# A change to a kernel

A Trainium2 kernel in raw Bass. Each change is traced through the code before it is run; then its result is given, and at the end why.

## The inputs

From the reference program:

~~~python
D_MODEL = 1024
BATCH = 1
SEQ = 512
DEPTH = 1
DEC_BATCH = 8
DEC_SEQ = 16
PAST_LEN = 256
CHUNK = 64
Q_BLOCK = 128
ROPE_THETA = 10000.0
EPS = 1e-6
RET_HEADS = 4
RET_DK = D_MODEL // RET_HEADS
RET_DV = 2 * RET_DK
RET_W_QK = RET_HEADS * RET_DK
RET_W_V = RET_HEADS * RET_DV
DIFF_HEADS = 8
DIFF_DH = D_MODEL // (2 * DIFF_HEADS)
DIFF_DV = 2 * DIFF_DH
DIFF_W_QK = DIFF_HEADS * 2 * DIFF_DH
DIFF_W_V = DIFF_HEADS * DIFF_DV
N_BRANCHES = 2
IN_COLS = 2 * RET_W_QK + 2 * RET_W_V + 2 * DIFF_W_QK + DIFF_W_V + N_BRANCHES * D_MODEL
N_GROUPS = 4
EXPERTS_PER_GROUP = 4
N_EXPERTS = N_GROUPS * EXPERTS_PER_GROUP
TOP_K = 2
D_EXPERT = 512
kernel_name = 'hybrid_retention_diffattn_hmoe_stream_step'
~~~

The reference program's inputs, by name, type and shape:

~~~text
x_prompt: float32 [1, 512, 1024]
x_sample: float32 [8, 16, 1024]
c_prompt: float32 [1, 1024]
c_sample: float32 [8, 1024]
cache_diff_k: float32 [1, 8, 256, 8, 128]
cache_diff_v: float32 [1, 8, 256, 8, 128]
state_ret: float32 [1, 8, 4, 256, 512]
w_ada: float32 [1, 1024, 6144]
b_ada: float32 [1, 6144]
norm1_g: float32 [1, 1024]
w_in: float32 [1, 1024, 11264]
diff_qnorm_g: float32 [1, 64]
diff_knorm_g: float32 [1, 64]
diff_lambda_q1: float32 [1, 64]
diff_lambda_k1: float32 [1, 64]
diff_lambda_q2: float32 [1, 64]
diff_lambda_k2: float32 [1, 64]
diff_subln_g: float32 [1, 128]
w_br_ret: float32 [1, 2048, 1024]
w_br_diff: float32 [1, 1024, 1024]
w_out: float32 [1, 1024, 1024]
norm2_g: float32 [1, 1024]
w_group: float32 [1, 1024, 4]
b_group: float32 [1, 4]
w_expert_router: float32 [1, 1024, 16]
b_expert: float32 [1, 16]
w1: float32 [1, 16, 1024, 512]
w3: float32 [1, 16, 1024, 512]
w2: float32 [1, 16, 512, 1024]
~~~

## The kernel

This version passes the check below. Parts that the changes do not touch are left out, as marked.

~~~python
import math
from contextlib import ExitStack
from typing import NamedTuple
import numpy as np
import concourse.bass as bass
from concourse import mybir
F32 = mybir.dt.float32
F32R = mybir.dt.float32r
I32 = mybir.dt.int32
BF16 = mybir.dt.bfloat16
ALU = mybir.AluOpType
ACT = mybir.ActivationFunctionType
AX = mybir.AxisListType.X
P = 128
D_MODEL = 1024
SEQ = 512
DEC_B = 8
DEC_L = 16
# ... lines 19 to 21 left out
NT = (SEQ + DEC_B * DEC_L) // P
NP_T = SEQ // P
KT = D_MODEL // P
RH, RDK, RDV = 4, 256, 512
DH, DDH, DDV = 8, 64, 128
# ... lines 27 to 48 left out
class Links:
    def __init__(self, eng, sem, base=0):
        self.eng, self.sem, self.base, self.n = eng, sem, base, 0
# ... lines 52 to 54 left out
    def sync(self):
        self.eng.wait_ge(self.sem, self.base + self.n)
# ... lines 57 to 96 left out
        before = [0] * NT
# ... lines 98 to 105 left out
def retention_order():
    pieces, banks, jobs = [], [], []
    five, four = range(NT), range(NP_T)
    ada = iter(range(16))
    def unit():
        u = next(ada)
# ... lines 112 to 134 left out
def phase_r(nc, io, K):
    NU = 16
    UW = W // 2
    UN = 2 * DEC_B
    NH = P // 32
    scoff = [0, 512, 896, 1152, 1280]
    o = retention_order()
    with ExitStack() as ctx:
        sem = lambda name: K.semaphore("r_" + name)
        many = lambda name, n: [sem(f"{name}{i}") for i in range(n)]
        raw, lo, hi = K.ring
        S = nc.alloc_sbuf_tensor_at("r_S", [P, 8, RDV], F32, offset=K.wts_at + 32768)
        ada_raw = [nc.alloc_sbuf_tensor_at("a_raw0", [P, KT, W], F32, offset=K.wts_at + 32768)]
        sb = Map(nc, K.phase_base, K.sbuf_end)
        K.acc_ret = sb("acc_ret", [P, NT, D_MODEL], F32)
        K.after_acc_ret = sb.at
# ... lines 151 to 168 left out
        uraw = sb("r_ada_raw", [P, KT, UW], F32)
# ... lines 170 to 172 left out
        mod = sb("r_mod", [P, 2, UW], F32)
# ... lines 174 to 178 left out
        st = sb("r_st", [P, 5, 8], F32)
        MR = 9 * 4 * D_MODEL // W
        parts = nc.alloc_sbuf_tensor_at("r_mod_parts", [P, NH, W], F32, offset=at_oT)
# ... lines 182 to 184 left out
        x = sa("a_x", [P, NT, D_MODEL], F32)
        at_xT = sa.at
        xT = sa("a_xT", [P, KT, NT * P], F32)
        sq = sa("a_sq", [P, D_MODEL], F32, at=at_xT)
        c10 = sa("a_c10", [10, D_MODEL], F32)
        mid = sa("a_mid", [P, KT, P], F32)
        modA = sa("a_mod", [P, 4 * W], F32)
        ada_raw += [sa(f"a_raw{i}", [P, KT, W], F32) for i in range(1, 4)]
        pj = K.pj
# ... lines 194 to 203 stand in the diff
        pj_done, pj_free = sem("pj_done"), many("pj_free", NT)
        sm_done, sm_free = sem("sm_done"), many("sm_free", 2)
        x_done, x_free = sem("cross_done"), sem("cross_free")
        tab_in, rope_in, S_in, S_out, Sp_out = sem("tab_in"), sem("rope_in"), many("S_in", 2), many("S_out", 2), sem("Sp_out")
        u_in, m_out = sem("unit_in"), many("mod_parts_out", 2)
# ... lines 209 to 214 left out
        w_in, w_ada = io["w_in"][0], io["w_ada"][0]
# ... lines 216 to 230 left out
        def job_done(eng, *job):
            eng.wait_ge(sm_done, o.job[job] + 1)
        def job_taken(eng, *job):
            eng.wait_ge(sm_free[o.job[job] % 2], o.job[job] // 2 + 1)
        def job_bank(*job):
            return sm[o.job[job] % 2]
        def job_free(*job):
            return sm_free[o.job[job] % 2]
        def bank_done(eng, name, t):
            eng.wait_ge(pj_done, o.done[name, t])
        def bank_taken(eng, name, t):
            eng.wait_ge(pj_free[t], o.turn[name, t] + 1)
        def strip(u):
            return 2 * (u % 2) + u % 4 // 2
        def stream(u):
            return u // DEC_B, 2 * strip(u) + u % DEC_B // 4
        def place_of(u):
# ... lines 248 to 261 stand in the diff
                    sp.wait_ge(*uses[weights[n // 4 - 1], p])
                if name[:2] == "QK":
                    for c, col in enumerate((COL_RQ, COL_RK)):
                        src = w_in[p * 256:(p + 1) * 256, col + h * RDK:col + (h + 1) * RDK].rearrange("(k r) n -> r k n", k=2)
                        sp.dma_start(raw[:, p, :, c * RDK:(c + 1) * RDK], src).then_inc(loaded[p], 16)
                elif name[:2] == "BR":
# ... lines 268 to 271 left out
            def load_unit(u):
# ... lines 273 to 276 left out
                sp.dma_start(uraw[:], w_ada[:, unit_cols(u)].rearrange("(k p) n -> p k n", p=P)).then_inc(u_in, 16)
            parts_home = io["mods"][1].rearrange("s p d -> (s p d)")
            def send_unit(u):
                job_taken(sp, "AD", u)
                home = parts_home.rearrange("(p c) -> p c", p=P)
                sp.dma_start(home[:, u * UW:(u + 1) * UW], mod[:, u % 2]).then_inc(m_out[u % 2], 16)
            def load_parts():
# ... lines 284 to 287 left out
                home = parts_home.rearrange("(j p c) -> p j c", j=NH, c=W)
# ... lines 289 to 339 left out
            sp.dma_start(K.ident[:], io["ident"]).then_inc(s_ident, 16)
            for t in range(NP_T):
                sp.dma_start(x[:, t], io["x_prompt"][0, t * P:(t + 1) * P, :]).then_inc(x_in[t], 16)
            sp.dma_start(x[:, NP_T], io["x_sample"].rearrange("b l d -> (b l) d")).then_inc(x_in[NP_T], 16)
# ... lines 344 to 346 left out
            sp.dma_start(modA[P - 1:P].rearrange("o (i s c) -> o i s c", s=2, c=UW),
                         io["b_ada"][:, 0:4 * W].rearrange("o (s i c) -> o i s c", s=2, c=UW)).then_inc(s_bias, 16)
            load_piece("QK0", 0)
            for i in range(1, 4):
                load_ada(i)
                load_piece("QK0", i)
# ... lines 353 to 356 left out
            for i, name in enumerate(weights[1:]):
# ... lines 358 to 360 left out
                for p in range(4 if name != "DK0" else 3):
# ... lines 362 to 371 left out
                    elif was == "QK0":
# ... lines 373 to 463 left out
        def _(act):
# ... lines 465 to 468 left out
            cT = pj[4][:, 0:10 * KT].rearrange("p (k c) -> p k c", c=10)
            act.activation(cS[:, :, 0:9], cT[:, :, 0:9], ACT.Copy).then_inc(cT_taken, 1)
            act.activation(gT[:].unsqueeze(2), cT[:, :, 9:10], ACT.Copy).then_inc(cT_taken, 1)
            for t in range(NT):
                act.wait_ge(x_in[t], 16)
                if t:
                    act.wait_ge(sumsq_x, t)
                act.activation(sq[:], x[:, t], ACT.Square, accum_out=st[:, 0, t:t + 1]).then_inc(sumsq_x, 1)
# ... lines 477 to 487 stand in the diff
                    act.wait_ge(mod_zero, 1)
                act.activation(modA[0:105, i * W:(i + 1) * W], sm[i % 2][0:105], ACT.Copy).then_inc(mod_copied, 1)
            def hi_h(k):
                act.wait_ge(h_done, k + 1)
                act.activation(K.hT_hi[:, k], xT[:, k], ACT.Copy).then_inc(h_hi, 1)
            def split_hi(name, p):
                act.wait_ge(loaded[p], loads[name, p])
                act.activation(hi[:, p], raw[:, p], ACT.Copy).then_inc(hi_done, 1)
            def take(name, dst, func, done=None):
                for t in range(NT):
                    bank_done(act, name, t)
                    act.activation(dst(t), pj[t][:], func).then_inc(pj_free[t], 1)
            def take_unit(u):
# ... lines 501 to 503 left out
                act.activation(mod[:, u % 2], job_bank("AD", u)[:, 0:UW], ACT.Copy).then_inc(job_free("AD", u), 1)
            def squares(h, t):
                bank, base = (X, RH * 0) if t == NP_T else (pj[t], 0)
# ... lines 507 to 512 left out
                act.activation(S_sq[:], bank[:], ACT.Square, accum_out=st[:, 0, t:t + 1]).then_inc(sumsq, 1)
            def take_state(h, d):
                job_done(act, "S", h, d)
                if h:
                    act.wait_ge(Sp_out, 32 * h)
                act.activation(S_p[:, d], job_bank("S", h, d)[:], ACT.Copy).then_inc(job_free("S", h, d), 1)
            def take_oT(h, t):
# ... lines 520 to 528 stand in the diff
                    hi_h(k)
            u = 0
            for h in range(RH + 1):
                first = f"QK{h}" if h < RH else "GR0"
                if h:
# ... lines 534 to 536 left out
                    split_hi(b, 0)
# ... lines 538 to 540 left out
                    act.activation(st[:, 2, 0:NT], st[:, 1, 0:NT], ACT.Sqrt).then_inc(std_done, 1)
                    split_hi(b, 1)
                    take_oT(h - 1, 2)
                    take_oT(h - 1, 3)
                    split_hi(b, 2)
                    take_oT(h - 1, 4)
                if h < RH:
                    follow = f"BR{h - 1}" if h else "V0"
                    if h == 0:
                        for p in range(3):
                            split_hi("V0", p)
                    take(first, lambda t: qk[:, t].rearrange("p a c -> p (a c)"), ACT.Copy)
                    split_hi(follow, 3)
                else:
                    take(first, lambda t: qk[:, t].rearrange("p a c -> p (a c)"), ACT.Sigmoid)
                    split_hi(f"BR{h - 1}", 3)
                if h:
                    follow = f"V{h}" if h < RH else "GR1"
                    take_unit(u + 1)
                    split_hi(follow, 0)
                    split_hi(follow, 1)
                    take_unit(u + 2)
                    split_hi(follow, 2)
                    split_hi(follow, 3)
# ... lines 565 to 569 left out
                for p in range(3):
                    split_hi(f"G{h}", p)
                for t in range(NT):
                    bank_done(act, f"V{h}", t)
                    ins = act.activation(v[:, t], pj[t][:], ACT.Copy)
                    if t == NP_T:
                        if h:
                            act.wait_ge(vk_out, 128 * h)
                        ins = act.activation(v4_hi[:], pj[t][:], ACT.Copy)
                    ins.then_inc(pj_free[t], 1)
                split_hi(f"G{h}", 3)
                follow = f"QK{h + 1}" if h + 1 < RH else "GR0"
                for p in range(3):
                    split_hi(follow, p)
# ... lines 584 to 586 left out
                split_hi(follow, 3)
# ... lines 588 to 591 left out
            for p in range(3):
                split_hi("DQ0", p)
            take("GR1", lambda t: v[:, t], ACT.Sigmoid)
            split_hi("DQ0", 3)
            for p in range(3):
                split_hi("DK0", p)
        @block.vector
        def _(dve):
            links = Links(dve, link)
            dve.memset(cS[:], 0.0).then_inc(zeroed, 1)
            dve.wait_ge(sumsq_x, NT)
            dve.tensor_scalar(st[:, 1, 0:NT], st[:, 0, 0:NT], 1.0 / D_MODEL, EPS, ALU.mult, ALU.add).then_inc(var_x, 1)
# ... lines 604 to 614 stand in the diff
                dve.wait_ge(modT_done, i + 1)
                if i == 0:
                    dve.wait_ge(cT_taken, 2)
                dve.scalar_tensor_tensor(scl[:, ks], mT[:, 1], 1.0, bc(gT[:, ks].unsqueeze(2), [P, 2, 9]), ALU.add, ALU.mult) \
# ... lines 619 to 627 stand in the diff
                    dve.tensor_tensor(K.hT_lo[:, k], xT[:, k], K.hT_hi[:, k].bitcast(F32), ALU.subtract).then_inc(h_lo, 1)
                for k in (2 * i, 2 * i + 1):
                    tail = xT[:, k, SEQ:].rearrange("p (b l) -> p b l", l=DEC_L)
                    part = mid[:, k].rearrange("p (b l) -> p b l", l=DEC_L)
                    links(dve.tensor_tensor(part, tail, both(scl, k), ALU.mult))
                    dve.tensor_scalar(xT[:, k, 0:SEQ], xT[:, k, 0:SEQ], scl[:, k, 0:1], shf[:, k, 0:1], ALU.mult, ALU.add)
                    links.sync()
# ... lines 635 to 641 stand in the diff
                a = qk[:, t].rearrange("p a (e c) -> p (a e) c", e=2)
                cos = bc(rope[:, t, 0].unsqueeze(1), [P, 4, P])
                sin = bc(rope[:, t, 1].unsqueeze(1), [P, 4, P])
                t1 = tmp[:, 0].rearrange("p (a e c) -> p a e c", a=2, e=2)
                t2 = tmp[:, 1].rearrange("p (a e c) -> p a e c", a=2, e=2)
                ae = qk[:, t].rearrange("p a (e c) -> p a e c", e=2)
                n = h * NT + ROPE_ORDER.index(t)
# ... lines 649 to 669 left out
            def gated_o(h, t):
                dve.wait_ge(sumsq, h * NT + t + 1)
                if t < NP_T:
                    bank_taken(dve, f"G{h}", t)
                    dve.tensor_tensor(gate[:, t], pj[t][:], gate[:, t], ALU.mult).then_inc(pj_free[t], 1)
                else:
                    dve.tensor_tensor(gate[:, t], X[:], gate[:, t], ALU.mult).then_inc(x_free, 1)
            def lo_oT(h, t):
                dve.wait_ge(oT_hi_done, h * NT + t + 1)
                s = (slice(None), slice(None), slice(t * P, (t + 1) * P))
# ... lines 680 to 692 left out
            def add_branch(h, j, t):
                bank_done(dve, f"BR{h}" + "ab"[j], t)
                a = K.acc_ret[:, t, j * W:(j + 1) * W]
                if h == 0:
                    ins = dve.tensor_scalar(a, pj[t][:], st[:, 3, t:t + 1], None, ALU.mult)
                else:
                    ins = dve.scalar_tensor_tensor(a, pj[t][:], st[:, 3, t:t + 1], a, ALU.mult, ALU.add)
                ins.then_inc(pj_free[t], 1)
            dve.wait_ge(rope_in, 32)
            for h in range(RH + 1):
                if h:
# ... lines 704 to 708 left out
                    dve.tensor_scalar(st[:, 1, 0:NT], st[:, 0, 0:NT], 1.0 / RDV, EPS, ALU.mult, ALU.add).then_inc(var_done, 1)
# ... lines 710 to 712 left out
                    rsqrt_steps(dve, links, st[:, 3, 0:NT], st[:, 1, 0:NT], st[:, 2, 0:NT], st[:, 4, 0:NT])
# ... lines 714 to 745 left out
            for j, name in enumerate(("GR0", "GR1")):
                src = (qk[:].rearrange("p t a c -> p t (a c)"), v)[j]
                if j:
                    sum_parts()
                for t in range(NT):
# ... lines 751 to 753 left out
                    dve.tensor_tensor(a, a, src[:, t], ALU.mult).then_inc(fin, 1)
        @block.tensor
        def _(pe):
            pe.wait_ge(s_ident, 32)
            pe.wait_ge(silu_done, 1)
            for k in range(KT):
                last = pe.transpose(pj[4][:, 10 * k:10 * k + 10], c10[:, k * P:(k + 1) * P], K.ident[0:10, 0:10])
            last.then_inc(cT_done, 1)
# ... lines 762 to 775 stand in the diff
                pe.wait_ge(mod_copied, i + 1)
                pe.wait_ge(s_sel, 16)
                pe.wait_ge(s_bias, 16)
                if i >= 2:
                    pe.wait_ge(scaled, 2 * (i - 1))
                for a in range(4):
                    m = 4 * i + a
                    at = 36 * (i % 2) + 9 * a
                    last = pe.matmul(X[:, at:at + 9], modA[:, m * P:(m + 1) * P], sel[:, 0:9], start=True, stop=True)
# ... lines 785 to 802 stand in the diff
                if n >= 2:
                    pe.wait_ge(sm_free[n % 2], n // 2)
                return sm[n % 2]
            def project(name, stat_hi, stat_lo, between):
                parts = [("", range(KT))] if name[:2] != "BR" else [("a", range(4)), ("b", range(4))]
                for part, ks in parts:
                    for k in ks:
                        i = k + (4 if part == "b" else 0)
# ... lines 811 to 814 left out
                        if name == "QK0":
                            pe.wait_ge(h_lo, k + 1)
                        for t in range(NT):
                            if name == "QK0":
                                in_start(k, t)
                            if k == 0:
                                turn = o.turn[name + part, t]
                                if turn:
                                    pe.wait_ge(pj_free[t], turn)
                                if part:
                                    job_taken(pe, "O", int(name[-1]), t)
                            s = slice(t * P, (t + 1) * P)
                            last = mm3(pe, pj[t][:], stat_hi[:, k, s], stat_lo[:, k, s], hi[:, p, kk], lo[:, p, kk],
                                       k == 0, k == ks[-1])
                            if k == ks[-1]:
                                last.then_inc(pj_done, 1)
                        if kk and k != ks[-1]:
                            last.then_inc(used, 1)
            def unit(u):
                out = small("AD", u)
                pe.wait_ge(u_in, 16 * (u + 1))
                for k in range(KT):
                    j = k % NH
                    last = pe.matmul(out[32 * j:32 * j + 32, 0:UW], cS[:, k], uraw[:, k], start=(k < NH), stop=(k >= KT - NH))
                last.then_inc(sm_done, 1)
            def turn_qk(h, t):
                pe.wait_ge(roped, h * NT + ROPE_ORDER.index(t) + 1)
                out = small("T", h, t)
                for a in range(4):
                    last = pe.transpose(out[:, a * P:(a + 1) * P], qk[:, t, a // 2, (a % 2) * P:(a % 2 + 1) * P], K.ident[:])
                last.then_inc(sm_done, 1)
            def scores(h, j):
# ... lines 847 to 849 left out
                ke = slice(j * P, (j + 1) * P)
                qs = slice(j * P, SEQ) if j < NP_T else ke
# ... lines 852 to 855 left out
            def values(h, i):
# ... lines 857 to 859 left out
                for j in range(i + 1):
# ... lines 861 to 863 left out
                    last = pe.matmul(pj[i][:], scT[:, c:c + P], v[:, j], start=(j == 0), stop=(j == i))
# ... lines 865 to 893 left out
            def turn_o(h, t):
                if t < NP_T:
                    bank_taken(pe, f"AV{h}", t)
                else:
                    pe.wait_ge(x_free, h + 1)
                out = small("O", h, t)
                for a in range(4):
# ... lines 901 to 910 stand in the diff
            def in_qk(h, u, i):
                if i == 0:
                    unit(u)
                elif i == 1:
                    steps(h, 8)
# ... lines 916 to 938 left out
            def in_gate(h, i):
# ... lines 940 to 952 left out
                elif i == 5:
                    steps(h, 2)
                elif i == 6:
                    cross(h, 1)
                    steps(h, 4)
# ... lines 958 to 968 stand in the diff
                if h == 0:
                    project("QK0", *hT, lambda i: None)
                else:
                    project(f"QK{h}" if h < RH else "GR0", *hT, lambda i: in_qk(h - 1, u, i))
                    project(f"BR{h - 1}", oT_hi, oT_lo, lambda i: in_branch(u + 1, i))
# ... lines 974 to 994 left out
class Attention:
# ... lines 996 to 1014 left out
    def stream(self, h, after, every=4, count=DEC_B):
# ... lines 1016 to 1025 left out
    def rows_squared(self, h, a):
        t = h - STEPS * RING_GROUPS.index(("K0", "V0", "K1", "V1")[2 * self.i + a]) - 2
        return t // 2 if 0 <= t < 2 * NT and t % 2 == 0 else None
    def rows_turned(self, h, a):
        return self.turns[a].index(h) if h in self.turns[a] else None
    def out_turned(self, h):
        return self.out.index(h) if h in self.out else None
# ... lines 1033 to 1070 left out
class Experts:
    def __init__(self, nc, io, K, ctx, banks):
        self.io, self.K = io, K
        sem = lambda name: K.semaphore("m_" + name)
        many = lambda name, n: [sem(f"{name}{i}") for i in range(n)]
        base, hT, wt = K.phase_base, K.hT_at, K.wts_at
        piece = lambda name, at, dt=F32: nc.alloc_sbuf_tensor_at("m_" + name, [P, 2, W], dt, offset=at)
        row = lambda name, at: nc.alloc_sbuf_tensor_at("m_" + name, [P, D_MODEL], F32, offset=at)
# ... lines 1079 to 1092 left out
        self.xe = [sb(f"m_xe{i}", [P, D_MODEL], F32) for i in range(2)]
        self.ot = [nc.alloc_sbuf_tensor_at(f"m_ot{i}", [P, NT, P], F32R, offset=hT + 32768 + 4096 * i) for i in range(2)]
        sb = Map(nc, wt + 32768, wt + 49152)
        self.xT = [[sb(f"m_xT{i}_{n}", [P, KT, P], F32R) for n in ("hi", "lo")] for i in range(2)]
# ... lines 1097 to 1105 left out
        self.yst = [sb(f"m_yst{i}", [P, D_MODEL], F32) for i in range(2)]
        self.y_hi = [nc.alloc_sbuf_tensor_at(f"m_y_hi{i}", [P, D_MODEL], F32R, offset=base + 40960 + 4096 * i) for i in range(2)]
        self.y_lo = [nc.alloc_sbuf_tensor_at(f"m_y_lo{i}", [P, D_MODEL], F32R, offset=wt + 40960 + 4096 * i) for i in range(2)]
# ... lines 1109 to 1127 left out
        self.loaded0, self.hi0_done, self.lo0_done = many("first_loaded", 4), sem("first_hi_done"), sem("first_lo_done")
        self.loaded, self.hi_done, self.lo_done = many("loaded", RING), sem("hi_done"), sem("lo_done")
        self.used, self.rounds_done, self.posm_done = sem("pieces_used"), sem("rounds_done"), sem("places_done")
        self.oh_done, self.slots_done, self.slots_taken = map(sem, ("chosen", "slots_done", "slots_taken"))
        self.xe_zero, self.go, self.xe_in, self.consts, self.tok_done = sem("xe_zero"), sem("pool_goes_on"), many("xe_in", 2), sem("consts_in"), sem("tok_done")
# ... lines 1133 to 1135 left out
        self.y_taken, self.y_out, self.ci_done, self.gath = sem("y_taken"), many("y_out", 2), sem("rows_found"), many("gathered", NT)
# ... lines 1137 to 1141 left out
    def rounds(self, eng):
        eng.wait_ge(self.rounds_done, 1)
# ... lines 1144 to 1251 left out
    def run_act(self, act):
        R = self.rounds(act)
        with act.Fori(0, R) as r:
            def high_part(n):
# ... lines 1256 to 1260 left out
                act.activation(self.hi[self.slot(n)][:], self.raw[self.slot(n)][:], ACT.Copy).then_inc(self.hi_done, 1)
# ... lines 1262 to 1271 left out
            def take_y(e, j):
# ... lines 1273 to 1276 left out
                if i < 0:
                    act.activation(self.yst[e % 2][:, j * W:(j + 1) * W], self.Y[j][:], ACT.Copy).then_inc(self.y_taken, 1)
                else:
                    act.wait_ge(self.w_in, r * 32 + 32)
                    act.activation(self.y_hi[i][:, j * W:(j + 1) * W], self.Y[j][:], ACT.Copy, scale=self.w_slot[:, i, i:i + 1]).then_inc(self.y_taken, 1)
            def weigh_rows(t):
                act.wait_ge(self.gath[t], r * 32 + 32)
                act.activation(self.gx[0][t][:], self.gx[0][t][:], ACT.Copy, scale=self.wv[:, 0, t:t + 1]).then_inc(self.weighed, 1)
            def take_a(e):
                act.wait_ge(self.at_done, r * N_EXP + e + 1)
                act.activation(self.aT[e][0][:], self.AT[:].rearrange("p (k c) -> p k c", c=P), ACT.Copy).then_inc(self.at_hi, 1)
# ... lines 1288 to 1321 left out
    def run_dve(self, dve, R, places_of, shares, late_weights):
        kind = lambda t: 0 if t < NP_T else 1
        with dve.Fori(0, R) as r:
# ... lines 1325 to 1353 left out
            def take_x(e):
                for k in range(2):
                    s = slice(4 * k, 4 * k + 4)
                    dve.wait_ge(self.t_hi, r * (2 * N_EXP) + 2 * e + k + 1)
                    dve.tensor_tensor(self.xT[e % 2][1][:, s], self.T[k][:].rearrange("p (k c) -> p k c", c=P),
                                      self.xT[e % 2][0][:, s].bitcast(F32), ALU.subtract).then_inc(self.t_lo, 1)
# ... lines 1360 to 1439 left out
    def run_pe(self, pe):
        K = self.K
        R = self.rounds(pe)
        with pe.Fori(0, R) as r:
# ... lines 1444 to 1451 left out
            def stay_busy(n):
                for i in range(n):
                    pe.matmul(self.Y[1][:, 0:P], K.ident[:], K.ident[:], start=True, stop=True)
            def turn_x(e):
                pe.wait_ge(*self.rows_in(r, e))
                if e:
                    pe.wait_ge(self.t_lo, r * (2 * N_EXP) + 2 * e)
                for k in range(2):
                    for a in range(4):
                        c = (4 * k + a) // 2 * 2 * P + a % 2
                        last = pe.transpose(self.T[k][:, a * P:(a + 1) * P], self.xe[e % 2][:, c:c + 2 * P - 1:2], K.ident[:])
                    last.then_inc(self.t_done, 1)
# ... lines 1464 to 1549 left out
def phase_d(nc, io, K):
    HH = 4
# ... lines 1552 to 1556 left out
    with ExitStack() as ctx:
        sem = lambda name: K.semaphore("d_" + name)
        many = lambda name, n: [sem(f"{name}{i}") for i in range(n)]
# ... lines 1560 to 1594 left out
        st = sb("d_st", [P, 5, NT * 8], F32)
        so = sb("d_so", [P, 5, NT * HH], F32)
        sm = sb("d_sm", [P, 4, 8], F32)
# ... lines 1598 to 1610 left out
        K.h2 = sb("g_h2", [P, NT, D_MODEL], F32, at=base + 20480)
# ... lines 1612 to 1619 left out
        K.x1 = sb("g_x1", [P, NT, D_MODEL], F32)
        K.wgt = sb("g_wgt", [P, 2, NT], F32)
        K.rounds = sb("g_rounds", [P, 4], I32)
# ... lines 1623 to 1634 left out
        K.after_small = sb.at
# ... lines 1636 to 1641 left out
        pj = K.pj
        B = [ctx.enter_context(nc.psum_tensor(f"d_B{i}", [P, W], F32)) for i in range(3)]
        loaded, hi_done, lo_done, used = many("w_loaded", 4), sem("w_hi_done"), sem("w_lo_done"), sem("w_used")
        pj_done, pj_free = sem("pj_done"), many("pj_free", NT)
        done, free = sem("small_done"), many("small_free", 3)
        rope_in, lam_in, mask_in, mask_set = map(sem, ("rope_in", "lambda_in", "masks_in", "masks_set"))
        spilled, acc_in, kc_in, vc_in = sem("acc_ret_spilled"), sem("acc_ret_in"), sem("kc_in"), many("vc_in", 2)
# ... lines 1649 to 1654 left out
        o_loaded, o_hi_done, o_lo_done = many("out_w_loaded", 4), sem("out_w_hi_done"), sem("out_w_lo_done")
        x_in, gt1_in, mods_in, small_in = map(sem, ("x_in", "gt1_in", "mods_in", "small_in"))
# ... lines 1657 to 1685 left out
        def piece_used(eng, name, p):
            if p < 3:
                eng.wait_ge(used, 3 * group(name) + p + 1)
            else:
                bank_done(eng, name, NT - 1)
        def bank_done(eng, name, t):
            eng.wait_ge(pj_done, group(name) * NT + t + 1)
        def bank_taken(eng, name, t):
            eng.wait_ge(pj_free[t], (group(name) if name != "Q0" else -1) + 2)
        def job_done(eng, *job):
            eng.wait_ge(done, jobs.number[job] + 1)
        def job_taken(eng, *job):
            eng.wait_ge(free[jobs.bank[job]], jobs.turn[job] + 1)
# ... lines 1699 to 1709 left out
        def _(sp):
# ... lines 1711 to 1727 left out
            def send_rows(name, i, src, out):
                flat = lambda ap: ap.rearrange("l h d -> l (h d)")[:, i * W:(i + 1) * W]
                sp.dma_start(flat(io[f"o_{name}_p"][0, 0]).rearrange("(t p) c -> p t c", p=P), src[:, 0:NP_T]).then_inc(out, 16)
                sp.dma_start(flat(io[f"o_{name}_s"][0].rearrange("b l h d -> (b l) h d")), src[:, NP_T]).then_inc(out, 16)
# ... lines 1732 to 1745 left out
            for s in range(STEPS * len(DIFF_GROUPS)):
# ... lines 1747 to 1778 left out
                if name == "BR1" and m == 0:
                    load_out(2)
                    job_done(sp, "O", 1, NT - 1)
                    sp.dma_start(gt1[:, 0], bc(mod_rows[0:1, 0], [P, D_MODEL])).then_inc(gt1_in, 16)
                    for b in range(DEC_B):
                        sp.dma_start(gt1[b * DEC_L:(b + 1) * DEC_L, 1], bc(mod_rows[b + 1:b + 2, 0], [DEC_L, D_MODEL])).then_inc(gt1_in, 16)
                if name == "BR1" and m == 5:
                    load_out(3)
                    sp.dma_start(K.x1[:, 0:NP_T], io["x_prompt"][0].rearrange("(t p) d -> p t d", p=P)).then_inc(x_in, 16)
                    sp.dma_start(K.x1[:, NP_T], io["x_sample"].rearrange("b l d -> (b l) d")).then_inc(x_in, 16)
# ... lines 1789 to 1808 left out
            sp.dma_start(moe.gt2[:, 0], bc(mod_rows[0:1, 3], [P, D_MODEL])).then_inc(moe.gt2_in, 16)
            for b in range(DEC_B):
                sp.dma_start(moe.gt2[b * DEC_L:(b + 1) * DEC_L, 1], bc(mod_rows[b + 1:b + 2, 3], [DEC_L, D_MODEL])).then_inc(moe.gt2_in, 16)
# ... lines 1812 to 1852 left out
        def _(act):
            def split_hi(name, p):
                act.wait_ge(loaded[p], 16 * (group(name) + (p == 3)))
                act.activation(hi[:, p], raw[:, p], ACT.Copy).then_inc(hi_done, 1)
            def take_rows(i, a, t):
# ... lines 1858 to 1861 left out
                act.activation(rows[a][:, t], pj[t][:], ACT.Copy).then_inc(pj_free[t], 1)
# ... lines 1863 to 1870 left out
            def take(name, t, dst):
                bank_done(act, name, t)
                act.activation(dst[:, t], pj[t][:], ACT.Copy).then_inc(pj_free[t], 1)
# ... lines 1874 to 1890 left out
            def take_T(i, a, t):
# ... lines 1892 to 1894 left out
                act.activation((qT, kT)[a][i][:, :, t * P:(t + 1) * P], job_bank("T", i, a, t)[:].rearrange("p (h c) -> p h c", c=P),
                               ACT.Copy).then_inc(job_free("T", i, a, t), 1)
            def exps(i, u, m):
# ... lines 1898 to 1903 left out
                act.activation(exp_of(u, m)[:, 0:nk], job_bank("S", i, u, m)[:, 0:nk], ACT.Exp,
                               bias=sm[:, u % 4, 2 + m:3 + m], accum_out=sm[:, u % 4, 4 + m:5 + m]).then_inc(job_free("S", i, u, m), 1)
# ... lines 1906 to 1917 left out
            def take_keys(i, b):
                for k in range(2):
# ... lines 1920 to 1922 left out
                    act.activation(kcT[:, :, k * P:(k + 1) * P], job_bank("K", i, b, k)[:].rearrange("p (h c) -> p h c", c=P),
                                   ACT.Copy).then_inc(job_free("K", i, b, k), 1)
# ... lines 1925 to 1932 left out
            def take_O(i, t):
# ... lines 1934 to 1936 left out
                src = job_bank("O", i, t)[:]
                if t < NP_T:
                    act.activation(oT[i][0][:, :, t * P:(t + 1) * P], src.rearrange("p (h c) -> p h c", c=P), ACT.Copy).then_inc(oT_hi_done, 1)
                else:
                    act.activation(oT[i][0][:, :, SEQ:].rearrange("p h (j c) -> p h j c", c=32),
                                   src.rearrange("p (j h c) -> p h j c", h=HH, c=32), ACT.Copy).then_inc(oT_hi_done, 1)
            for t in range(NT):
                take_rows(0, 0, t)
            for s in range(STEPS * len(DIFF_GROUPS)):
# ... lines 1946 to 1960 left out
                if (name, m) in (("BR0", 17), ("BR1", 4), ("BR1", 9), ("BR1", 14)):
                    p = 0 if name == "BR0" else m // 5 + 1
                    act.wait_ge(o_loaded[p], 16)
                    act.activation(o_hi[:, p], o_raw[:, p], ACT.Copy).then_inc(o_hi_done, 1)
# ... lines 1965 to 1988 left out
            def take_merged(t):
                for a in range(2):
# ... lines 1991 to 1993 left out
                    act.activation(mT[t % 2][0][:, 4 * a:4 * a + 4], B[a][:].rearrange("p (k c) -> p k c", c=P), ACT.Copy).then_inc(m_hi, 1)
# ... lines 1995 to 2003 left out
            def take_h2(t, a):
# ... lines 2005 to 2007 left out
                act.activation(h2T[t % 2][:, 4 * a:4 * a + 4], turned_bank(t, a)[:].rearrange("p (k c) -> p k c", c=P), ACT.Copy).then_inc(h_taken, 1)
# ... lines 2009 to 2012 left out
            for t in range(NT):
# ... lines 2014 to 2024 left out
                if t < NP_T:
                    act.wait_ge(moe.loaded0[t], 16)
                    act.activation(moe.hi0[t][:], moe.raw0[t][:], ACT.Copy).then_inc(moe.hi0_done, 1)
# ... lines 2028 to 2036 left out
        def _(dve):
# ... lines 2038 to 2076 left out
            def rotate(i, a, t):
# ... lines 2078 to 2090 left out
                dve.tensor_tensor(x, x, bc(st[:, 3, t * 8:(t + 1) * 8].unsqueeze(2), [P, 8, DDH]), ALU.mult).then_inc(roped, 1)
# ... lines 2092 to 2110 left out
                dve.tensor_scalar(o[i][:, t, h * P:(h + 1) * P], job_bank("P", i, u)[:, 0:P], sm[:, u % 4, 6:7], None, ALU.mult) \
# ... lines 2112 to 2145 left out
            def lo_O(i, t):
                dve.wait_ge(oT_hi_done, i * NT + t + 1)
                src, his, los = job_bank("O", i, t)[:], oT[i][0], oT[i][1]
                if t < NP_T:
                    s = (slice(None), slice(None), slice(t * P, (t + 1) * P))
                    src, his, los = src.rearrange("p (h c) -> p h c", c=P), his[s], los[s]
                else:
                    src = src.rearrange("p (j h c) -> p h j c", h=HH, c=32)
                    his, los = (x[:, :, SEQ:].rearrange("p h (j c) -> p h j c", c=32) for x in (his, los))
                dve.tensor_tensor(los, src, his.bitcast(F32), ALU.subtract).then_inc(job_free("O", i, t), 1)
# ... lines 2156 to 2160 left out
            for s in range(STEPS * len(DIFF_GROUPS)):
# ... lines 2162 to 2209 left out
                if name == "BR1" and m == 0:
                    for t in range(NT):
                        bank_done(dve, "BR0", t)
                        dve.wait_ge(gate_done, t + 1)
                        dve.tensor_tensor(sg[:, t, 0:W], pj[t][:], sg[:, t, 0:W], ALU.mult).then_inc(pj_free[t], 1)
# ... lines 2215 to 2218 left out
            def merge(t):
                bank_done(dve, "BR1", t)
                dve.wait_ge(gate_done, t + 1)
                dve.tensor_tensor(sg[:, t, W:], pj[t][:], sg[:, t, W:], ALU.mult).then_inc(pj_free[t], 1)
# ... lines 2223 to 2230 left out
            def add_out(t, j):
# ... lines 2232 to 2235 left out
                dve.tensor_tensor(gated[:, j], pj[b][:], gt1[:, kind(t), half_of(j)], ALU.mult).then_inc(pj_free[b], 1)
# ... lines 2237 to 2239 left out
            def norm_x(t):
# ... lines 2241 to 2243 left out
                dve.tensor_scalar(gst[:, 2, c], gst[:, 4, c], 1.0 / D_MODEL, EPS, ALU.mult, ALU.add).then_inc(x1_var, 1)
# ... lines 2245 to 2258 left out
            dve.wait_ge(x_in, 32)
# ... lines 2260 to 2328 left out
        def _(pe):
# ... lines 2330 to 2340 left out
            def scores(i, u):
# ... lines 2342 to 2347 left out
                part = [slice(m * DDH, (m + 1) * DDH) for m in range(2)]
                for m in (1, 0):
                    pe.matmul(out[m][:, 0:nk], qT[i][part[m], h, t * P:(t + 1) * P], kT[i][part[m], h, 0:nk], start=True, stop=False)
                for m in (1, 0):
                    pe.matmul(out[m][:, nk - CHUNK:nk], mp[part[m], 0:P], mp[part[m], P:P + CHUNK], start=False, stop=True).then_inc(done, 1)
# ... lines 2353 to 2492 left out
            def stay_busy(n):
                for i in range(n):
                    pe.matmul(pj[3][:, 0:P], K.ident[:], K.ident[:], start=True, stop=True)
# ... lines 2496 to 2605 left out
    K = type("K", (), {})()
    K.sbuf_end = nc.sbuf_usable_end if not callable(nc.sbuf_usable_end) else nc.sbuf_usable_end()
# ... lines 2608 to 2610 left out
def program(nc, io, stop=None):
    with ExitStack() as ctx:
        K, sb = setup(nc)
# ... lines 2614 to 2616 left out
        K.semaphore = semaphore
        K.ident = sb("ident", [P, P], F32)
        K.g16 = sb("g16", [P, RH], F32)
        K.pj = [ctx.enter_context(nc.psum_tensor(f"pj{i}", [P, W], F32)) for i in range(NT)]
        K.wts_at = sb.at
        K.ring = (nc.alloc_sbuf_tensor_at("ring_raw", [P, 4, 2, W], F32, offset=K.wts_at),
                  nc.alloc_sbuf_tensor_at("ring_lo", [P, 4, 2, W], F32R, offset=K.wts_at),
                  nc.alloc_sbuf_tensor_at("ring_hi", [P, 4, 2, W], F32R, offset=K.wts_at + 16384))
        sb.at = K.hT_at = K.wts_at + 49152
        K.hT_hi = sb("hT_hi", [P, KT, NT * P], F32R)
        K.hT_lo = sb("hT_lo", [P, KT, NT * P], F32R)
        K.phase_base = sb.at
# ... lines 2629 to 2658 left out
~~~

## The check

Each version is built for the chip and then run in the instruction-level simulator with its race detector on. The run must end, and the outputs must be finite and agree with the reference within bounds. A version can fail by a data race, a semaphore race, a deadlock, NaN or inf, wrong values, a read of memory that it has not written, or a refusal by the build. The simulator fills memory that was never written with NaN and refuses most reads of bytes that still belong to an earlier tile.

## Change 1, to the kernel above

~~~diff
--- before.py
+++ after.py
@@ -194,10 +194,11 @@
         sm = [ctx.enter_context(nc.psum_tensor(f"r_sm{i}", [P, W], F32)) for i in range(2)]
         X = ctx.enter_context(nc.psum_tensor("r_X", [P, W], F32))
         s_c, s_ident, s_sel, s_bias = map(sem, ("c_in", "ident_in", "sel_in", "bias_in"))
-        x_in, a_in = many("x_in", NT), many("ada_in", 4)
+        x_in, a_in = many("x_in", NT), many("ada_in", 8)
         silu_done, zeroed, mod_zero, cT_done, cT_taken = map(sem, ("silu_done", "zeroed", "mod_zeroed", "cT_done", "cT_taken"))
         mod_done, mod_copied, modT_done = map(sem, ("mod_done", "mod_copied", "modT_done"))
         sumsq_x, var_x, std_x, rstd_x, xn_done, xT_done = map(sem, ("x_sumsq", "x_var", "x_std", "x_rstd", "xn_done", "xT_done"))
+        xn_dve = sem("xn_done_dve")
         xT_a, xT_d, scaled, h_done, h_hi, h_lo, link = map(
             sem, ("xT_taken_act", "xT_taken_dve", "scaled", "h_done", "hT_hi_done", "hT_lo_done", "dve_link"))
         loaded, hi_done, lo_done, used = many("w_loaded", 4), sem("w_hi_done"), sem("w_lo_done"), sem("w_used")
@@ -248,14 +249,20 @@
             return 2 * (u % 4 // 2) + u % DEC_B // 4, u % 2
         def unit_cols(u):
             return slice((4 * W) + u * UW, (4 * W) + (u + 1) * UW)
+        XT_ACT, XT_DVE = (0, 2, 4, 5, 6, 7, 8), (1, 3, 9)
+        XN_ACT, XN_DVE = (2, 4), (0, 1, 3)
+        def turned_x(eng, q):
+            eng.wait_ge(*((xT_a, XT_ACT.index(q) + 1) if q in XT_ACT else (xT_d, XT_DVE.index(q) + 1)))
         def quarter(q):
             return (slice(None), slice(4 * (q // NT), 4 * (q // NT) + 4), slice(q % NT * P, (q % NT + 1) * P))
         @block.sync
         def _(sp):
             def load_ada(i):
-                for part in range(2):
-                    src = w_ada[:, part * D_MODEL + i * UW:part * D_MODEL + (i + 1) * UW].rearrange("(k p) n -> p k n", p=P)
-                    sp.dma_start(ada_raw[i][:, :, part * UW:(part + 1) * UW], src).then_inc(a_in[i], 16)
+                for half in range(2):
+                    ks = slice(4 * half, 4 * half + 4)
+                    for part in range(2):
+                        src = w_ada[:, part * D_MODEL + i * UW:part * D_MODEL + (i + 1) * UW].rearrange("(k p) n -> p k n", p=P)
+                        sp.dma_start(ada_raw[i][:, ks, part * UW:(part + 1) * UW], src[:, ks]).then_inc(a_in[2 * i + half], 16)
             def load_piece(name, p):
                 n, h = o.piece[name, p], int(name[-1])
                 if n >= 4:
@@ -477,11 +484,11 @@
             act.wait_ge(var_x, 1)
             act.activation(st[:, 2, 0:NT], st[:, 1, 0:NT], ACT.Sqrt).then_inc(std_x, 1)
             act.wait_ge(rstd_x, 1)
-            for t in range(3):
+            for t in XN_ACT:
                 act.activation(x[:, t], x[:, t], ACT.Copy, scale=st[:, 3, t:t + 1]).then_inc(xn_done, 1)
             def take_xT(q):
                 act.wait_ge(xT_done, q + 1)
-                act.activation(xT[quarter(q)], pj[q % 4][:].rearrange("p (k c) -> p k c", c=P), ACT.Copy).then_inc(xT_a, 1)
+                act.activation(xT[quarter(q)], pj[q % NT][:].rearrange("p (k c) -> p k c", c=P), ACT.Copy).then_inc(xT_a, 1)
             def take_mod(i):
                 act.wait_ge(mod_done, i + 1)
                 if i == 0:
@@ -520,9 +527,17 @@
                 job_done(act, "O", h, t)
                 act.activation(oT_hi[:, :, t * P:(t + 1) * P], job_bank("O", h, t)[:].rearrange("p (k c) -> p k c", c=P),
                                ACT.Copy).then_inc(oT_hi_done, 1)
-            for q in range(0, 2 * NT, 2):
+            take_xT(0)
+            take_mod(0)
+            take_xT(2)
+            split_hi("QK0", 0)
+            for q in (4, 5, 6):
                 take_xT(q)
-            for i in range(4):
+            hi_h(0)
+            for q in (7, 8):
+                take_xT(q)
+            hi_h(1)
+            for i in range(1, 4):
                 take_mod(i)
                 split_hi("QK0", i)
                 for k in (2 * i, 2 * i + 1):
@@ -604,11 +619,13 @@
             dve.wait_ge(std_x, 1)
             rsqrt_steps(dve, links, st[:, 3, 0:NT], st[:, 1, 0:NT], st[:, 2, 0:NT], st[:, 4, 0:NT])
             dve.sem_inc(rstd_x, 1)
-            for t in (3, 4):
-                dve.tensor_scalar(x[:, t], x[:, t], st[:, 3, t:t + 1], None, ALU.mult).then_inc(xT_d, 1)
-            for q in range(1, 2 * NT, 2):
+            for t in XN_DVE:
+                dve.tensor_scalar(x[:, t], x[:, t], st[:, 3, t:t + 1], None, ALU.mult).then_inc(xn_dve, 1)
+            def take_xT(q):
                 dve.wait_ge(xT_done, q + 1)
-                dve.tensor_copy(xT[quarter(q)], pj[q % 4][:].rearrange("p (k c) -> p k c", c=P)).then_inc(xT_d, 1)
+                dve.tensor_copy(xT[quarter(q)], pj[q % NT][:].rearrange("p (k c) -> p k c", c=P)).then_inc(xT_d, 1)
+            take_xT(1)
+            take_xT(3)
             def modulate(i):
                 ks = slice(2 * i, 2 * i + 2)
                 mT = X[:, 36 * (i % 2):36 * (i % 2) + 36].rearrange("p (s k c) -> p s k c", s=2, c=9)
@@ -619,9 +636,9 @@
                    .then_inc(scaled, 1)
                 dve.tensor_copy(shf[:, ks], mT[:, 0]).then_inc(scaled, 1)
                 dve.wait_ge(scaled, 2 * i + 2)
-                if i == 0:
-                    dve.wait_ge(xT_a, NT)
-                    dve.wait_ge(xT_d, NT + 2)
+                if i in (0, 2):
+                    for q in range(NT * i // 2, NT * i // 2 + NT):
+                        turned_x(dve, q)
                 both = lambda a, k: bc(a[:, k, 1:9].unsqueeze(2), [P, DEC_B, DEC_L])
                 def lo_h(k):
                     dve.wait_ge(h_hi, k + 1)
@@ -635,7 +652,9 @@
                     dve.tensor_tensor(tail, part, both(shf, k), ALU.add).then_inc(h_done, 1)
                 for k in (2 * i, 2 * i + 1):
                     lo_h(k)
-            for i in range(4):
+            modulate(0)
+            take_xT(9)
+            for i in range(1, 4):
                 modulate(i)
             def rotate(h, t):
                 bank_taken(dve, f"QK{h}", t)
@@ -762,14 +781,15 @@
             pe.wait_ge(cT_taken, 2)
             def stay_busy(n):
                 for i in range(n):
-                    pe.matmul(pj[4][:, 0:P], K.ident[:], K.ident[:], start=True, stop=True)
+                    pe.matmul(sm[1][:, 0:P], K.ident[:], K.ident[:], start=True, stop=True)
             stay_busy(36)
             def ada(i):
-                pe.wait_ge(a_in[i], 32)
                 if i >= 2:
                     pe.wait_ge(mod_copied, i - 1)
                 for k in range(KT):
                     j = k % NH
+                    if j == 0:
+                        pe.wait_ge(a_in[2 * i + k // NH], 32)
                     last = pe.matmul(sm[i % 2][32 * j:32 * j + 32], cS[:, k], ada_raw[i][:, k], start=(k < NH), stop=(k >= KT - NH))
                 last.then_inc(mod_done, 1)
             def turn_mod(i):
@@ -785,18 +805,15 @@
                 last.then_inc(modT_done, 1)
             def turn_x(q):
                 t = q % NT
-                if t >= 3:
-                    pe.wait_ge(xT_d, t - 2)
+                if t in XN_ACT:
+                    pe.wait_ge(xn_done, XN_ACT.index(t) + 1)
                 else:
-                    pe.wait_ge(xn_done, t + 1)
-                if q >= 4:
-                    if q % 2:
-                        pe.wait_ge(xT_d, (q - 4) // 2 + 1 + 2)
-                    else:
-                        pe.wait_ge(xT_a, (q - 4) // 2 + 1)
+                    pe.wait_ge(xn_dve, XN_DVE.index(t) + 1)
+                if q >= NT:
+                    turned_x(pe, q - NT)
                 for a in range(4):
                     k = 4 * (q // NT) + a
-                    last = pe.transpose(pj[q % 4][:, a * P:(a + 1) * P], x[:, t, k * P:(k + 1) * P], K.ident[:])
+                    last = pe.transpose(pj[q % NT][:, a * P:(a + 1) * P], x[:, t, k * P:(k + 1) * P], K.ident[:])
                 last.then_inc(xT_done, 1)
             def small(*job):
                 n = o.job[job]
@@ -901,10 +918,9 @@
                     last = pe.transpose(out[:, a * P:(a + 1) * P], gate[:, t, a * P:(a + 1) * P], K.ident[:])
                 last.then_inc(sm_done, 1)
             def in_start(k, t):
-                if (k, t) == (0, 0):
-                    pe.wait_ge(xT_a, NT)
-                    pe.wait_ge(xT_d, NT + 2)
-                elif (k, t) in ADA_AT:
+                if k == 0:
+                    turned_x(pe, NT + t)
+                if (k, t) in ADA_AT:
                     ada(1 + ADA_AT.index((k, t)))
                 elif (k, t) in TURN_AT:
                     turn_mod(1 + TURN_AT.index((k, t)))
@@ -958,11 +974,15 @@
                 else:
                     steps(h, 6)
             ADA_AT, TURN_AT = ((0, 2), (2, 1), (3, 2)), ((1, 0), (2, 4), (4, 0))
-            for q in range(2 * NT):
+            turn_x(0)
+            turn_x(1)
+            ada(0)
+            turn_x(2)
+            turn_x(3)
+            turn_mod(0)
+            for q in range(4, 2 * NT):
                 turn_x(q)
-            ada(0)
-            turn_mod(0)
-            stay_busy(12)
+            stay_busy(6)
             hT = (K.hT_hi, K.hT_lo)
             u = 0
             for h in range(RH + 1):
~~~

### Trace

1. Hunks in order.
 - Semaphores: `a_in` grows from 4 to 8; `xn_dve` is new.
 - Helpers: `XT_ACT`/`XT_DVE`, `XN_ACT`/`XN_DVE` and `turned_x`. `load_ada` now sends four DMAs per i, two per k-half.
 - ACT: normalises tiles 2 and 4; `take_xT` reads `pj[q % NT]`; the takes for q=0,2,4..8 are interleaved with `take_mod(0)`, `split_hi("QK0", 0)`, `hi_h(0)` and `hi_h(1)`.
 - DVE: normalises 0, 1, 3 on `xn_dve`; takes q=1, 3, then `modulate(0)`, then q=9. The waits in `modulate` sit at i=0 and i=2.
 - PE: `stay_busy` moves from `pj[4]` to `sm[1]`; `ada` waits per half; `turn_x` uses five banks; `in_start` waits per bank; the start order is rebuilt.

2. `load_ada`. For i=0 the halves are ks 0:4 and 4:8. Two parts each add 16 to `a_in[0]`, then to `a_in[1]`. For i=3 the indices are 6 and 7, inside 8. `src[:, ks]` is [128,4,256], and so is the destination slice. `ada` waits at j==0, so at k=0 on `a_in[2*i]` and at k=4 on `a_in[2*i+1]`, each for 32. That is the full count of both DMAs on that semaphore, which the Trainium skill's DMA page gives as the point where the data has landed. Every k is covered.

3. Normalisation. DVE has passed `dve.wait_ge(sumsq_x, NT)`, so all five Squares have read x before tiles 0, 1, 3 are overwritten. ACT passes `rstd_x` before scaling 2 and 4. On PE: t=0 needs `xn_dve`≥1, t=1 ≥2, t=3 ≥3; t=2 needs `xn_done`≥1, t=4 ≥2. Each semaphore has one incrementing engine, in the order of its tuple. Counts agree.

4. Do increments of `xT_a` and `xT_d` match the indices? ACT issues takes 0, 2, 4, 5, 6, 7, 8, giving counts 1..7. DVE issues 1, 3, 9, giving 1..3. The former two normalisation increments on `xT_d` are gone, and so is the "+ 2" in the printed waits. Other users of these counters in left-out lines cannot be read.

5. PSUM banks in `turn_x`. q=0..4 take pj[0..4]. pj[4] held cT, which ACT has read: `pe.wait_ge(cT_taken, 2)` precedes. q=5 waits for take 0 (`xT_a`≥1), q=6 for take 1 (`xT_d`≥1), q=7 for take 2 (`xT_a`≥2), q=8 for take 3 (`xT_d`≥2), q=9 for take 4 (`xT_a`≥3). Each is the previous reader of that bank, so no PE write meets a reader.

6. Does QK0 then overwrite banks still being read? At k=0, `turned_x(pe, NT + t)`: t=0 q5 `xT_a`≥4; t=1 ≥5; t=2 ≥6; t=3 ≥7; t=4 q9 `xT_d`≥3. The wait stands before `mm3` on `pj[t]`, and bank (5+t)%5 is t.

7. `stay_busy` on `sm[1]`. With the old bank, the second burst would meet DVE reading pj[4] for q=9. In `sm[1]` the only other early writer is `ada(1)`, on the same PE queue and later, and matmuls complete in program order. `ada(1)` starts each quadrant with start=True at k<4, so the dummy products are overwritten and their bits cleared. ACT first reads `sm[1]` in `take_mod(1)`, after `mod_done`≥2. Bank `sm[0]`, read by `take_mod(0)`, differs.

8. Deadlock over the start. PE: turn 0, 1, `ada(0)`, turn 2, 3, `turn_mod(0)`, turn 4. `turn_mod(0)` needs `mod_copied`≥1. ACT gets there after take 0 (`xT_done`≥1) and `mod_done`≥1, both earlier on PE; `mod_zero` comes from left-out lines, and the DVE code in that stretch shows no memset of modA. DVE takes 1 and 3 (`xT_done`≥4) without depending on it. ACT then takes 2, splits QK0 piece 0, which rests on a DMA only, and takes 4, 5, 6.

9. Could `modulate(0)` block the takes? It waits for `modT_done`≥1, then turned 0..4: `xT_a`≥3 after take 4, `xT_d`≥2. ACT's takes 5 and 6 need turns 5 and 6, which need counts already reached. Then `hi_h(0)` waits `h_done`≥1 from DVE, which raises it before `lo_h(0)`. Takes 7 and 8 need turns 7, 8: `xT_a`≥2, `xT_d`≥2, both met. `hi_h(1)` needs `h_done`≥2, which DVE issues before its `lo_h(0)`. So `lo_h(0)` and `lo_h(1)` are released, and take 9 follows turn 9, which needed only `xT_a`≥3. No cycle.

10. Steady trips. PE passes `h_lo`≥1 and runs k=0; at (0,2) `ada(1)`, whose bank is free. Take 9 comes after `modulate(0)`, needing nothing further from PE. At k=1 `turn_mod(1)` needs `mod_copied`≥2 from `take_mod(1)`, fed by `ada(1)`. `modulate(1)` follows, releasing k=2 and 3. `ada(2)` at (2,1) and `turn_mod(2)` at (2,4) feed `modulate(2)` before k=4. `ada(3)` at (3,2) and `turn_mod(3)` at (4,0) feed k=6. The last trip closes too.

11. Bank X: `turn_mod(1)` writes columns 36..71 while `modulate(0)` may read 0..35? `h_lo`≥2 precedes k=1's `in_start`, after `modulate(0)` has read X. `turn_mod(2)` likewise follows `h_lo`≥3, and `turn_mod(3)` follows `h_lo`≥5.

12. xT data. Quarters 0..4 fill k=0..3 for all tiles, and quarters 5..9 fill k=4..7. `modulate(0)` and `(1)` touch k 0..3 after turned 0..4. At i=2 `range(5, 10)` gives `xT_a`≥7, `xT_d`≥3, before k=4 is read. ACT's takes 7 and 8 write k=4..7 while DVE modulates k=0,1: disjoint bytes. `sq` shares xT's first 4096 bytes; its writes ended before `sumsq_x` reached 5, which DVE waited for.

13. `hi_h(0)` now writes `hT_hi` while PE still transposes x. The `sa` base is left out. The printed base of `sb` is `K.phase_base`, after hT; no printed line shows x sharing hT. Each of `hi_h(0..7)` and each QK0 split still runs once, in counter order.

14. Five more semaphores are requested; the total cannot be formed from the printed lines. All new operands are existing kinds: DVE copies PSUM to SBUF in fp32, and PE writes PSUM.

15. Forecast: no fault follows from the printed lines. The riskiest access is QK0's first write to pj[4] while DVE's late take 9 may still read it; `turned_x(pe, NT + t)` with `xT_d`≥3 closes it. Remaining doubt lies in left-out users of the old counts and the semaphore total.

Verdict before the run: it passes the check (chance of passing: 86 in 100).

### Result

The version passed the check.

## Why change 1 passed

A near version failed with a semaphore race:

~~~text
SemaphoreRace: PE (I-2254) waits for semaphore $109 r_ada_in0 >= 32, which can be met by SP (I-109) (incremented it to 16), SP (I-110) (incremented it to 32) and also by SP (I-111) (incremented it to 48), SP (I-112) (incremented it to 64): on hardware the wait may pass after either.
~~~

From that version to this one:

~~~diff
--- before.py
+++ after.py
@@ -195,5 +195,5 @@
         X = ctx.enter_context(nc.psum_tensor("r_X", [P, W], F32))
         s_c, s_ident, s_sel, s_bias = map(sem, ("c_in", "ident_in", "sel_in", "bias_in"))
-        x_in, a_in = many("x_in", NT), many("ada_in", 4)
+        x_in, a_in = many("x_in", NT), many("ada_in", 8)
         silu_done, zeroed, mod_zero, cT_done, cT_taken = map(sem, ("silu_done", "zeroed", "mod_zeroed", "cT_done", "cT_taken"))
         mod_done, mod_copied, modT_done = map(sem, ("mod_done", "mod_copied", "modT_done"))
@@ -263,5 +263,5 @@
                     for part in range(2):
                         src = w_ada[:, part * D_MODEL + i * UW:part * D_MODEL + (i + 1) * UW].rearrange("(k p) n -> p k n", p=P)
-                        sp.dma_start(ada_raw[i][:, ks, part * UW:(part + 1) * UW], src[:, ks]).then_inc(a_in[i], 16)
+                        sp.dma_start(ada_raw[i][:, ks, part * UW:(part + 1) * UW], src[:, ks]).then_inc(a_in[2 * i + half], 16)
             def load_piece(name, p):
                 n, h = o.piece[name, p], int(name[-1])
@@ -790,5 +790,5 @@
                     j = k % NH
                     if j == 0:
-                        pe.wait_ge(a_in[i], 32 + 8 * k)
+                        pe.wait_ge(a_in[2 * i + k // NH], 32)
                     last = pe.matmul(sm[i % 2][32 * j:32 * j + 32], cS[:, k], ada_raw[i][:, k], start=(k < NH), stop=(k >= KT - NH))
                 last.then_inc(mod_done, 1)
~~~

The easiest place to break is the split of `load_ada` into halves. Four DMAs now fill each `ada_raw[i]`, and `ada` waits twice so that k=0..3 can start before the second half lands.

The passing version gives each half its own semaphore: `a_in[2 * i + half]`. Each receives two DMAs of 16, and `pe.wait_ge(a_in[2 * i + k // NH], 32)` asks for the full total, so only both DMAs of that half together can meet it.

The near version put all four on `a_in[i]` and waited for `32 + 8 * k`, which is 32 at k=0 and 64 at k=4. The message names `r_ada_in0 >= 32`, with I-109 and I-110 counting to 32 and I-111 and I-112 to 64: increments of the second half can help meet the first wait. The differing lines are exactly these. The wait for 64 would be a full total.

The rule is in the message, and the Trainium skill's DMA page agrees: DMAs in flight on one semaphore can fill each other's count before the earlier data has landed. Before the change, `pe.wait_ge(a_in[i], 32)` covered the only two DMAs on that semaphore.

The rebuilt bank order holds through `turned_x`: QK0's first write to each `pj[t]` follows the take of quarter `NT + t`. Chip behaviour: not run.

The trace in hindsight. Step 2 decided it: it recounted two DMAs of 16 per half and matched them to a wait for the full 32, the very point where the near version fails. Steps 5 and 6 recount correctly against `XT_ACT` and `XT_DVE`, and steps 8 to 10 order the start without a cycle.



Steps 4, 8, 13 and 14 rested partly on left-out lines: other users of the counters, who raises `mod_zero`, the base of `sa`, and the semaphore total. The pass settles these for the build and the simulator: the five added semaphores fit, and no unseen use of the old counts failed.

To carry over. When a load is split so that its consumer can start on the first part, it is enough that each partial wait counts the full total of that part's DMAs, and that any increment of its semaphore that it does not count is ordered after the wait or after the increments it counts; a semaphore that only that part's DMAs increment gives this.
